# A change to a kernel

A Trainium2 kernel in raw Bass. Each change is traced through the code before it is run; then its result is given, and at the end why.

## The inputs

From the reference program:

~~~python
D_MODEL = 1024
BATCH = 1
SEQ = 512
DEPTH = 4
N_MIXERS = 4
EPS = 1e-6
D_FF = 2816
FFN_CONV = 3
D_RNN = 1280
LRU_BLOCKS = 10
LRU_BLK = D_RNN // LRU_BLOCKS
LRU_CONV = 4
LRU_C = 8.0
D_INNER = 2 * D_MODEL
SSD_HEAD_DIM = 64
SSD_HEADS = D_INNER // SSD_HEAD_DIM
SSD_GROUPS = 4
SSD_HPG = SSD_HEADS // SSD_GROUPS
SSD_STATE = 128
SSD_CONV = 4
SSD_CHUNK = 128
SSD_GN = SSD_GROUPS * SSD_STATE
SSD_CONV_DIM = D_INNER + 2 * SSD_GN
SSD_IN = D_INNER + SSD_CONV_DIM + SSD_HEADS
SWA_HEAD_DIM = 64
SWA_Q_HEADS = D_MODEL // SWA_HEAD_DIM
SWA_KV_HEADS = 4
SWA_GQA = SWA_Q_HEADS // SWA_KV_HEADS
SWA_IN = (SWA_Q_HEADS + 2 * SWA_KV_HEADS) * SWA_HEAD_DIM
WINDOW = 128
SWA_BLOCK = 128
ROPE_THETA = 500000.0
ROT_DIM = SWA_HEAD_DIM // 4
HGRN_EXPAND = 128
HGRN_HEADS = D_MODEL // HGRN_EXPAND
HGRN_DK = HGRN_EXPAND
HGRN_DV = D_MODEL // HGRN_HEADS
HGRN_FD = HGRN_HEADS * HGRN_DK
HGRN_IN = 2 * HGRN_FD + 2 * D_MODEL
HGRN_CHUNK = 64
N_LRU = (DEPTH + 3) // 4
~~~

The reference program's inputs, by name, type and shape:

~~~text
x: float32 [1, 512, 1024]
mix_norm: float32 [4, 1024]
ffn_norm: float32 [4, 1024]
ffn_w_up: float32 [4, 1024, 5632]
ffn_conv_w: float32 [4, 3, 5632]
ffn_conv_b: float32 [4, 5632]
ffn_w_down: float32 [4, 2816, 1024]
lru_w_in: float32 [1, 1024, 2560]
lru_conv_w: float32 [1, 4, 1280]
lru_conv_b: float32 [1, 1280]
lru_w_gate: float32 [1, 10, 128, 256]
lru_b_gate: float32 [1, 10, 256]
lru_lambda: float32 [1, 1280]
lru_w_out: float32 [1, 1280, 1024]
ssd_w_in: float32 [1, 1024, 5152]
ssd_conv_w: float32 [1, 4, 3072]
ssd_conv_b: float32 [1, 3072]
ssd_dt_bias: float32 [1, 32]
ssd_a_log: float32 [1, 32]
ssd_d: float32 [1, 32]
ssd_norm: float32 [1, 2048]
ssd_w_out: float32 [1, 2048, 1024]
swa_w_in: float32 [1, 1024, 1536]
swa_q_norm: float32 [1, 64]
swa_k_norm: float32 [1, 64]
swa_sinks: float32 [1, 16]
swa_w_out: float32 [1, 1024, 1024]
hgrn_w_in: float32 [1, 1024, 4096]
hgrn_norm: float32 [1, 128]
hgrn_w_out: float32 [1, 1024, 1024]
hgrn_lower_bounds: float32 [4, 1024]
~~~

## The kernel

This version passes the check below. Parts that the changes do not touch are left out, as marked.

~~~python
from contextlib import ExitStack
import numpy as np
import concourse.bass as bass
from concourse import mybir
ALU = mybir.AluOpType
ACT = mybir.ActivationFunctionType
AX = mybir.AxisListType
F32 = mybir.dt.float32
BF16 = mybir.dt.bfloat16
F32R = mybir.dt.float32r
I32 = mybir.dt.int32
P = 128
S = 512
D = 1024
DT = D // P
DEPTH = 4
EPS = 1e-6
FF_T = 2816 // P
LRU_T = 1280 // P
LRU_C = 8.0
SSD_T = 2048 // P
SSD_G = 4
SSD_TG = SSD_T // SSD_G
# ... lines 24 to 26 left out
HG_H = 8
RING = 4
PANEL = DT * P
PIECE = 2 * P
# ... lines 31 to 40 stand in the diff
def out_words(job):
    words = {out_panel(job, o, i): (k1 - k0) * P for o in range(DT) for i, (k0, k1) in enumerate(OUT_PARTS[job])}
    return [words[i] for i in range(len(words))]
MIXER_IN = (("lru", 2 * LRU_T), ("ssd", 1 + 10 * SSD_G), ("swa", 12), ("hgrn", 4 * HG_H))
# ... lines 45 to 50 left out
PARAMS = {}
def _columns():
    at = 0
# ... lines 54 to 66 left out
def _constants():
    at = 0
# ... lines 69 to 75 left out
class Core:
    def __init__(self, nc, ctx, dram):
# ... lines 78 to 83 left out
        self.w1 = sb("w_big", [P, RING, PANEL], F32R)
        self.w2 = sb("w_rest", [P, RING, PANEL], BF16)
        self.x1 = sb("x_big", [P, DT, S], F32R)
        self.x2 = sb("x_rest", [P, DT, S], BF16)
        self.rstd = sb("rstd", [P, S])
        self.factor = sb("inner_factor", [P, S])
        self.sq = sb("x_sq", [P, 2, S])
        self.sqsum = sb("x_sqsum", [P, S])
        self.par = sb("params", [P, NPARAM])
        self.shifted_gain = sb("shifted_gain", [P, 2 * DEPTH * DT])
        self.con = sb("consts", [P, NCONST])
        base = self._at
        self.y1 = sb("y_big", [P, SSD_T, S], F32R)
        self.y2 = sb("y_rest", [P, SSD_T, S], BF16)
        self.arena_at = self._at
# ... lines 99 to 106 stand in the diff
        self.ffn_raw = sb("ffn_raw", [P, 2, 2, S + 2])
        self.ffn_silu = sb("ffn_silu_out", [P, 2, S])
        self.ps = ctx.enter_context(nc.psum_tensor("psum", [P, 8, S], F32))
        self._sems = {}
        self.rounded, self.pads = 0, 0
        self.panel0, self.tile0, self.bank0, self.count, p, t, bank = {}, {}, {}, {}, 0, 0, 0
        for name, sizes in ORDER:
            tiles = DT if name in OUT_PARTS else len(sizes)
            if name == "swa_out":
                bank = 2
            self.panel0[name], self.tile0[name], self.bank0[name] = p, t, bank
            self.count[name] = len(sizes)
            p, t, bank = p + len(sizes), t + tiles, (bank + tiles) % 4
    def sb(self, name, shape, dt=F32):
        size = int(np.prod(shape[1:])) * (2 if dt == BF16 else 4)
# ... lines 122 to 129 stand in the diff
        return self._sems[name]
    def p(self, name, i=0):
        a, n = PARAMS[name]
        assert i < n if isinstance(i, int) else True
        return self.par[:, bass.ds(i + a, 1)]
# ... lines 135 to 139 left out
    def bank(self, job, i):
        return (self.bank0[job] + i) % 4
    def free(self, job, i):
        return self.tile0[job] + i + 1
    def evicted(self, job, i):
        return 4 + self.tile0[job] + i + 1
    def split(self, job, i):
        return self.panel0[job] + i + 1
    def used(self, job, i):
        return self.panel0[job] + i + 1
def weights_sync(sp, k, n):
    job, i, words = PANELS[n]
    if n >= RING:
        sp.wait_ge(k.s("panel_split"), n - RING + 1)
    sp.dma_start(k.w[:, n % RING, 0:words], k.dram[job][i][:, 0:words]).then_inc(k.s(f"panel_landed{n % RING}"), 16)
def round_until(act, k, last):
    while k.rounded <= min(last, len(PANELS) - 1):
        n = k.rounded
        slot, lo, words = n % RING, PANEL // 2 if n == 0 else 0, PANELS[n][2]
        if n >= RING:
            act.wait_ge(k.s("panel_used"), n - RING + 1)
        act.wait_ge(k.s(f"panel_landed{slot}"), 16 * (n // RING + 1))
        act.activation(k.w1[:, slot, lo:words], k.w[:, slot, lo:words], ACT.Copy, scale=(SHIFT - 1) / SHIFT
                       ).then_inc(k.s("panel_big"), 1)
        k.rounded += 1
def round_ahead(act, k, job, i):
    round_until(act, k, k.panel0[job] + i + RING)
def weights_gpsimd(pool, k, n):
    slot, lo, words = n % RING, PANEL // 2 if n == 0 else 0, PANELS[n][2]
    pool.wait_ge(k.s("panel_big"), n + 2)
    for at in range(lo, words, PIECE):
# ... lines 171 to 188 stand in the diff
                   ).then_inc(k.s("panel_big"), 1)
def first_rest(dve, k):
    half = PANEL // 2
# ... lines 192 to 200 stand in the diff
    for q in range(k0, k1):
        if fresh is not None:
            pe.wait_ge(k.s("x_hi"), DT * fresh + q + 1)
        pe.matmul(out, k.w1[:, slot, q * m:(q + 1) * m], k.x1[:, q, :], start=q == 0, stop=False)
def in_rest(pe, k, job, i, k0=0, k1=DT, m=P, fresh=None, bank=None):
    slot = k.slot(job, i)
    out = k.ps[0:m, k.bank(job, i) if bank is None else bank, :]
    for q in range(k0, k1):
        if fresh is not None:
            pe.wait_ge(k.s("x_split"), DT * fresh + q + 1)
        mm = pe.matmul(out, k.w2[:, slot, q * m:(q + 1) * m], k.x2[:, q, :], start=False, stop=q == DT - 1)
    if k1 == DT:
        mm.then_inc(k.s("panel_used"), 1)
def in_tile(pe, k, job, i, k0=0, k1=DT, m=P, fresh=None, bank=None):
    in_big(pe, k, job, i, k0, k1, m, fresh, bank)
    pe.wait_ge(k.s("panel_split"), k.split(job, i))
    in_rest(pe, k, job, i, k0, k1, m, fresh, bank)
def in_begin(pe, k, job, i):
    pe.wait_ge(k.s("panel_big"), k.split(job, i) + 1)
    pe.wait_ge(k.s("banks_free"), k.free(job, i))
def out_steps(pe, k, job, o, k0, k1, y1, y2):
    out, kt = k.ps[:, k.bank(job, o), :], OUT_PARTS[job][-1][1]
    for part, (p0, p1) in enumerate(OUT_PARTS[job]):
# ... lines 224 to 241 left out
def gain(k, c, o, n=1):
    a = PARAMS["ffn_norm" if c % 2 else "mix_norm"][0] + DT * (c // 2) + o
    return k.par[:, a:a + n]
# ... lines 245 to 249 left out
def residual_scalar(act, k, c, job):
    for o in range(DT):
        at = DT * c + o
        if job is not None:
            last = out_panel(job, o, len(OUT_PARTS[job]) - 1)
            round_ahead(act, k, job, last - 1)
            act.wait_ge(k.s("banks_free"), k.evicted(job, o))
# ... lines 257 to 262 stand in the diff
            act.wait_ge(k.s("x_split"), DT * c + o - 1)
        act.activation(k.ps[:, 5 + o % 2, :], k.x[:, o, :], ACT.Identity, scale=gain(k, c, o)
                       ).then_inc(k.s("x_scaled"), 1)
        if o >= 3:
            act.wait_ge(k.s("sq_summed"), (DT - 1) * c + o - 2)
        act.activation(k.sq[:, o % 2, :] if o else k.ps[:, 7, :], k.x[:, o, :], ACT.Square
                       ).then_inc(k.s("x_squared"), 1)
# ... lines 270 to 284 stand in the diff
        return
    dve.wait_ge(k.s("x_squared"), DT * c + o + 1)
    if o > 1:
        dve.wait_ge(k.s("sq_summed"), (DT - 1) * c + o - 1)
    dve.tensor_tensor(k.ps[:, 7, :] if o < DT - 1 else k.sqsum[:, :], k.sq[:, o % 2, :], k.ps[:, 7, :], ALU.add
                      ).then_inc(k.s("sq_summed"), 1)
def split_x(dve, k, c, o):
    dve.wait_ge(k.s("x_hi"), DT * c + o + 1)
# ... lines 293 to 309 stand in the diff
        add_to_residual(dve, k, job, o)
        if c is not None:
            split_x(dve, k, c, o)
            sum_squares(dve, k, c, o)
def add_to_residual(dve, k, job, o):
    dve.wait_ge(k.s("panel_used"), k.used(job, out_panel(job, o, len(OUT_PARTS[job]) - 1)))
    x = k.x[:, o, :]
    dve.scalar_tensor_tensor(x, k.ps[:, k.bank(job, o), :], SHIFT, x, ALU.mult, ALU.add
                             ).then_inc(k.s("banks_free"), 1)
def inverse_root(act, k, out, mean, name, n, shift=1.0):
    act.activation(out, mean, ACT.Ln, bias=k.p("eps" if shift == 1.0 else "eps_shifted"), scale=shift ** -2
                   ).then_inc(k.s(name + "_log"), 1)
    act.wait_ge(k.s(name + "_log"), n)
    act.activation(out, out, ACT.Exp, scale=-0.5).then_inc(k.s(name), 1)
# ... lines 324 to 334 left out
def norm_tensor(pe, k, c):
    if c == 0:
        pe.wait_ge(k.s("consts_landed"), 16)
    pe.wait_ge(k.s("sq_summed"), (DT - 1) * (c + 1))
    pe.matmul(k.ps[:, 4, :], k.c("mean"), k.sqsum[:, :], start=True, stop=True
              ).then_inc(k.s("norm_summed"), 1)
class Chain:
    def __init__(self, eng, k, name):
        self.eng, self.k, self.name, self.n = eng, k, name, 0
    def __call__(self, ins):
        self.n += 1
        ins.then_inc(self.k.s(self.name), 1)
        self.eng.wait_ge(self.k.s(self.name), self.n)
class Arena:
    def __init__(self, k, at=0):
        self.k, self.at = k, at
    def take(self, *shape, dt=F32):
        n = int(np.prod(shape))
        words = n if dt != BF16 else (n + 1) // 2
        v = self.k.arena[:, self.at:self.at + words]
        self.at += words
        assert self.at <= self.k.arena.shape[1], self.at
        if dt != F32:
            v = v.bitcast(dt)
        if len(shape) == 1:
            return v
        names = "abcd"[:len(shape)]
        return v.rearrange("p (%s) -> p %s" % (" ".join(names), " ".join(names)),
                           **{n: s for n, s in zip(names, shape)})
# ... lines 364 to 368 left out
    job = f"up{l}"
    for i in range(2 * FF_T):
        in_begin(pe, k, job, i)
        in_tile(pe, k, job, i, fresh=None if i else 2 * l + 1)
        if i == 0:
            norm_tensor(pe, k, 2 * l + 1)
    job, early = f"dn{l}", OUT_EARLY[f"dn{l}"]
# ... lines 376 to 381 left out
def ffn_scalar(act, k, l):
    n, job = FF_T * l, f"up{l}"
    def biased(j, half, out, signal):
        act.wait_ge(k.s("banks_free"), k.evicted(job, up_panel(j, half)))
        act.activation(out, k.ffn_raw[:, j % 2, half, 2:], ACT.Identity,
                       bias=k.p("ffn_conv_b", j + (l * 2 * FF_T + half * FF_T)),
                       scale=k.p("ffn_conv_w", j + ((l * 3 + 2) * 2 * FF_T + half * FF_T))
                       ).then_inc(k.s(signal), 1)
    def high(j):
        act.wait_ge(k.s("ffn_gated"), n + j + 1)
        act.activation(k.g1[:, j, :], k.ps[:, lin_bank(j), :], ACT.Copy, scale=1 / SHIFT
                       ).then_inc(k.s("ffn_hi"), 1)
# ... lines 394 to 410 left out
def ffn_vector(dve, k, l):
# ... lines 412 to 415 left out
        job, i = f"up{l}", up_panel(j, half)
# ... lines 417 to 421 left out
        for tap in (1, 0):
# ... lines 423 to 427 left out
    def gate(j):
        out = k.ps[:, lin_bank(j), :]
        taps(j, 0, out, "ffn_lin_biased", "ffn_lin_tapped")
        dve.wait_ge(k.s("ffn_lin_tapped"), 2 * (n + j + 1))
        dve.wait_ge(k.s("ffn_silu"), n + j + 1)
        dve.tensor_tensor(out, out, k.ffn_silu[:, j % 2, :], ALU.mult).then_inc(k.s("ffn_gated"), 1)
    def rest(j):
        dve.wait_ge(k.s("ffn_hi"), n + j + 1)
        dve.scalar_tensor_tensor(k.g2[:, j, :], k.g1[:, j, :].bitcast(F32), 1 - SHIFT, k.ps[:, lin_bank(j), :],
                                 ALU.mult, ALU.add).then_inc(k.s("g_split"), 1)
    for j in range(FF_T):
# ... lines 439 to 443 left out
        if j:
            rest(j - 1)
    gate(FF_T - 1)
    rest(FF_T - 1)
# ... lines 448 to 457 stand in the diff
    chained(dve.tensor_tensor(z, e, z, ALU.mult))
    chained(dve.tensor_tensor(e, z, z, ALU.mult))
    chained(dve.tensor_scalar(size, e, 1.0 / 17, None, ALU.mult))
    for odd in (15, 13, 11, 9, 7, 5, 3):
        chained(dve.scalar_tensor_tensor(size, size, 1.0 / odd, e, ALU.add, ALU.mult))
    chained(dve.scalar_tensor_tensor(size, size, 1.0, z, ALU.add, ALU.mult))
    chained(dve.scalar_tensor_tensor(out, size, 2.0, out, ALU.mult, ALU.add))
# ... lines 465 to 653 stand in the diff
    def __init__(self, k):
        a = Arena(k)
        self.x = k.y.rearrange("p (g t) s -> p g t s", t=SSD_TG)
# ... lines 657 to 660 left out
        self.raw = a.take(2, S + 3)
# ... lines 662 to 675 left out
        self.dtx, self.size, self.e, self.q = (k.y[:, SSD_TG + n, :] for n in range(4))
# ... lines 677 to 682 left out
SSD_EARLY_ORDER = [(o, q) for o in range(SSD_EARLY) for q in range(SSD_T // 2)]
SSD_EARLY_ORDER += [(o, q) for o in range(SSD_EARLY) for q in range(SSD_T // 2, SSD_EARLY_K)]
def ssd_events():
    ev = [("dt", 0, 0)]
    last = None
    for g in range(SSD_G):
        for i in range(10):
# ... lines 690 to 701 left out
            last = (g, i)
# ... lines 703 to 722 left out
def ssd_tensor(pe, k):
    b = SsdBuffers(k)
    job = "ssd_in"
# ... lines 726 to 728 left out
        in_tile(pe, k, job, 0, m=SSD_ROWS, fresh=2)
# ... lines 730 to 740 left out
            out_steps(pe, k, "ssd_out", o, q, q + 1, k.y1, k.y2)
# ... lines 742 to 758 left out
        pe.wait_ge(k.s("banks_free"), k.evicted(job, ssd_tile(g, 5)))
# ... lines 760 to 786 left out
    def seg(g, r):
# ... lines 788 to 794 left out
        bank = 5 + r % 2
# ... lines 796 to 850 left out
def ssd_scalar(act, k):
# ... lines 852 to 866 left out
    def conv(g, i):
        act.wait_ge(k.s("ssd_raw"), 10 * g + i + 1)
        if i < 6:
            ch = ssd_channel(g, i)
            act.activation(ssd_conv(k, g, i), b.raw[:, i % 2, 3:], ACT.Identity, bias=k.p("ssd_conv_b", ch),
                           scale=k.p("ssd_conv_w", 3 * 24 + ch)).then_inc(k.s("ssd_biased"), 1)
# ... lines 873 to 894 left out
    def out(g, r):
        if r % 2:
# ... lines 897 to 900 left out
            act.activation(k.sq[:, t % 2, :], b.x[:, g, r // 2, :], ACT.Square,
                           scale=mean_scale(SSD_TG * P)).then_inc(k.s("ssd_sq"), 1)
# ... lines 903 to 910 left out
    def early(g, n):
        used = [at for at, (o, q) in enumerate(SSD_EARLY_ORDER) if q in (7, 15) and at < 3 * n]
# ... lines 913 to 919 left out
def ssd_vector(dve, k):
    b = SsdBuffers(k)
    job = "ssd_in"
    R = slice(0, SSD_ROWS)
    pad(dve, k, b.raw[:, :, 0:3])
    norm_vector(dve, k, 2)
    def dt(g, i):
# ... lines 927 to 930 left out
        dve.wait_ge(k.s("panel_used"), k.used(job, 0))
        dve.tensor_tensor(b.dtx[R], k.ps[R, k.bank(job, 0), :], k.rstd[R], ALU.mult
                          ).then_inc(k.s("banks_free"), 1)
        dve.wait_ge(k.s("banks_free"), k.evicted(job, 0))
# ... lines 935 to 941 stand in the diff
        chain(dve.tensor_tensor_scan(b.dtx[R], b.start[R], b.size[R], 0.0, ALU.mult, ALU.add))
        hi, mid = b.e[R].bitcast(BF16)[:, 0:S], b.e[R].bitcast(BF16)[:, S:2 * S]
        chain(dve.tensor_copy(hi, b.dtx[R]))
# ... lines 945 to 949 left out
        dve.tensor_scalar(b.ncs3[R], b.cs3[R], -1.0, None, ALU.mult).then_inc(k.s("ssd_cs"), 1)
# ... lines 951 to 960 left out
    def conv(g, i):
        dve.wait_ge(k.s("panel_used"), k.used(job, ssd_tile(g, i)))
        conv, ci = ssd_conv(k, g, i), 6 * g + i
# ... lines 964 to 971 left out
        for n, tap in enumerate((2, 1, 0)):
# ... lines 973 to 989 left out
    def states(g, part):
        def decay(c):
            dve.wait_ge(k.s("ssd_prev"), 5 * g + 2 * c - 1)
            dve.tensor_tensor(by_head(b.prev[:, c, :]), by_head(b.prev[:, c - 1, :]), heads_of(b.dec, c, g),
                              ALU.mult).then_inc(k.s("ssd_prev"), 1)
# ... lines 995 to 1039 left out
        dve.wait_ge(k.s("banks_free"), k.evicted(job, ssd_tile(g, 9)))
# ... lines 1041 to 1050 left out
    def finish(g, _):
# ... lines 1052 to 1061 left out
        def rest(t):
            n = SSD_TG * g + t
            dve.wait_ge(k.s("ssd_y_hi"), n + 1)
            dve.scalar_tensor_tensor(k.y2[:, n, :], k.y1[:, n, :].bitcast(F32), 1 - SHIFT, k.ps[:, finish_bank(t), :],
                                     ALU.mult, ALU.add).then_inc(k.s("ssd_y_split"), 1)
# ... lines 1067 to 1076 left out
HG_HALVES = 8
# ... lines 1078 to 1094 left out
HG_EARLY = [(HG_H * HG_HALVES + n, n // 3, n % 3 * 2, n % 3 * 2 + 2) for n in range(9)]
HG_EARLY += [(HG_H * HG_HALVES + 10, 3, a, a + 2) for a in (0, 2, 4)]
HG_EARLY += [(HG_H * HG_HALVES + 10, o, 6, HG_EARLY_K) for o in range(4)]
def hgrn_events():
    ev = []
    for slot in range((HG_H - 1) * HG_HALVES + HG_TAIL_AT + HG_TAIL):
        h, half = divmod(slot, HG_HALVES)
# ... lines 1102 to 1115 left out
    job = "hgrn_in"
    chunk = [slice(c * P, (c + 1) * P) for c in range(NC)]
    def half(h, i):
        n, part = 4 * h + i // 2, i % 2
# ... lines 1120 to 1125 left out
        _, o, k0, k1 = HG_EARLY[i]
        pe.wait_ge(k.s("hgrn_y_split"), k1)
        out_steps(pe, k, "hgrn_out", o, k0, k1, k.y1, k.y2)
# ... lines 1129 to 1186 left out
    job = "hgrn_in"
# ... lines 1188 to 1225 left out
    job = "hgrn_in"
# ... lines 1227 to 1245 left out
        which = i // 2
        n = 4 * h + which
        bank = k.bank(job, n)
# ... lines 1249 to 1256 left out
        dve.tensor_tensor(place, k.ps[:, bank, :], k.rstd[:, :], ALU.mult).then_inc(k.s("banks_free"), 1)
# ... lines 1258 to 1333 left out
        t, at = self.table, 0
# ... lines 1335 to 1337 left out
        self.raw = a.take(2, S)
# ... lines 1339 to 1344 left out
        self.mx, self.neg, self.sum, self.esink, self.inv = (a.take(2, 2, 2) for _ in range(5))
SWA_SCORE_AT = 12
SWA_EARLY = [(24, 0, 0, 2), (25, 0, 2, 4), (25, 1, 0, 2), (26, 1, 2, 4), (27, 0, 4, 5), (27, 1, 4, 5),
# ... lines 1348 to 1376 left out
    job = "swa_in"
# ... lines 1378 to 1380 left out
            pe.wait_ge(k.s("banks_free"), 4 + k.tile0[job] + max(i - 1, 0))
        half = DT // 2
# ... lines 1383 to 1386 left out
        _, o, k0, k1 = SWA_EARLY[i]
# ... lines 1388 to 1390 left out
        out_steps(pe, k, "swa_out", o, k0, k1, k.y1, k.y2)
# ... lines 1392 to 1462 left out
def swa_scalar(act, k):
    b = SwaBuffers(k)
    job = "swa_in"
# ... lines 1466 to 1493 left out
    def scale(t, m):
# ... lines 1495 to 1513 left out
def swa_vector(dve, k):
    b = SwaBuffers(k)
    job = "swa_in"
# ... lines 1517 to 1546 left out
    def score(t, m):
# ... lines 1548 to 1558 left out
        at = sink0 + 8 * (t // 4) + t % 4
# ... lines 1560 to 1565 left out
    def scale(t, m):
# ... lines 1567 to 1590 left out
def program(nc, dram, layers):
    with ExitStack() as ctx:
# ... lines 1593 to 1595 left out
        def _(sp):
            n, half = PARAMS["ffn_norm"][0], PANEL // 2
# ... lines 1598 to 1607 left out
            for j in (2, 3):
                sp.dma_start(k.w[:, j, 0:PANEL], dram["lru_in"][j]).then_inc(k.s(f"panel_landed{j}"), 16)
            sp.dma_start(LruBuffers(k).gate_w, dram["lru_gates"]).then_inc(k.s("lru_gate_landed"), 16)
            for n in range(RING, len(PANELS)):
                weights_sync(sp, k, n)
            for o in range(DT):
                sp.wait_ge(k.s("banks_free"), k.evicted(f"dn{layers[-1]}", o))
                sp.dma_start(dram["out"][:, o, :], k.x[:, o, :]).then_inc(k.s("out_stored"), 16)
            sp.wait_ge(k.s("out_stored"), 16 * DT)
        @block.gpsimd
# ... lines 1618 to 1625 stand in the diff
                MIX_TENSOR[l](pe, k)
                out_tensor(pe, k, f"{MIXER[l]}_out", f"{MIXER[l]}_y_split", OUT_BEGUN[l])
                ffn_tensor(pe, k, l)
        @block.scalar
        def _(act):
# ... lines 1631 to 1634 left out
            for l in layers:
                MIX_SCALAR[l](act, k)
                act.wait_ge(k.s("gains_shifted"), 2 * DEPTH)
# ... lines 1638 to 1642 left out
                    norm_scalar(act, k, 2 * l + 2)
        @block.vector
        def _(dve):
            dve.memset(k.rstd[:, :], 0.0).then_inc(k.s("banks_free"), 4)
# ... lines 1647 to 1655 stand in the diff
                ffn_vector(dve, k, l)
                residual_vector(dve, k, 2 * l + 2 if l != layers[-1] else None, f"dn{l}")
MIXER = ("lru", "ssd", "swa", "hgrn")
def panels(w, kt, groups):
    w = w.reshape(kt, P, -1)
    return np.stack([np.ascontiguousarray(w[:, :, g].transpose(1, 0, 2)).reshape(P, -1) for g in groups])
# ... lines 1662 to 1664 left out
    for part, (k0, k1) in enumerate(OUT_PARTS[job]):
# ... lines 1666 to 1669 left out
def span(*starts, width=P):
    return np.concatenate([np.arange(a, a + width) for a in starts])
def columns(v):
    return np.ascontiguousarray(np.asarray(v).reshape(-1, P).T)
def ssd_panels(w):
    x, B, C, dt = SSD_T * P, 2 * SSD_T * P, (2 * SSD_T + SSD_G) * P, (2 * SSD_T + 2 * SSD_G) * P
    first = panels(w, DT, [span(dt, dt, dt, width=SSD_DT)])
    first = np.pad(first, ((0, 0), (0, 0), (0, DT * P - first.shape[2])))
    groups = []
    for g in range(SSD_G):
        at = SSD_TG * P * g
# ... lines 1681 to 1686 left out
def swa_table():
# ... lines 1688 to 1704 left out
    half = (i[:, None] // 64 == i // 64) / 64
# ... lines 1706 to 1709 left out
    return np.stack(m, axis=1).astype(np.int32)
def layout(inputs):
    a = {n: np.asarray(v) for n, v in inputs.items()}
    out = {"x": a["x"][0].T.reshape(DT, P, S).transpose(1, 0, 2)}
# ... lines 1714 to 1720 stand in the diff
        "eps": np.full((P, 1), EPS, np.float32),
        "eps_shifted": np.full((P, 1), EPS / SHIFT ** 2, np.float32),
        "mix_norm": columns(a["mix_norm"]), "ffn_norm": columns(a["ffn_norm"]),
# ... lines 1724 to 1772 left out
~~~

## The check

Each version is built for the chip and then run in the instruction-level simulator with its race detector on. The run must end, and the outputs must be finite and agree with the reference within bounds. A version can fail by a data race, a semaphore race, a deadlock, NaN or inf, wrong values, a read of memory that it has not written, or a refusal by the build. The simulator fills memory that was never written with NaN and refuses most reads of bytes that still belong to an earlier tile.

## Change 1, to the kernel above

~~~diff
--- before.py
+++ after.py
@@ -31,10 +31,10 @@
 SHIFT = 512.0
 def parts(bounds):
     return list(zip(bounds, bounds[1:]))
-OUT_PARTS = {"lru_out": parts((0, 5, 10)), "ssd_out": parts((0, 8, 16)), "swa_out": parts((0, 8)),
+OUT_PARTS = {"lru_out": parts((0, 8, 10)), "ssd_out": parts((0, 8, 16)), "swa_out": parts((0, 8)),
              "hgrn_out": parts((0, 8))}
 OUT_PARTS.update({f"dn{l}": parts((0, 8, 15, 22)) for l in range(DEPTH)})
-OUT_EARLY = {"lru_out": 2, "ssd_out": 4, "swa_out": 2, "hgrn_out": 4, **{f"dn{l}": 2 for l in range(DEPTH)}}
+OUT_EARLY = {"lru_out": 4, "ssd_out": 4, "swa_out": 2, "hgrn_out": 4, **{f"dn{l}": 2 for l in range(DEPTH)}}
 def out_panel(job, o, part):
     early, n = OUT_EARLY[job], len(OUT_PARTS[job])
     return part * early + o if o < early else n * o + part
@@ -99,8 +99,6 @@
         self.arena = sb("arena", [P, (SBUF_END - self._at) // 4])
         self._at = base
         self.y = sb("y_plain", [P, SSD_T, S])
-        self.lru_gate_big = self.over_arena("lru_gate_big", LRU_PAIRS_AT, [P, LRU_T * 256], F32R)
-        self.lru_conv_big = self.over_arena("lru_conv_big", LRU_PAIRS_AT + LRU_T * 256, [P, 2, S], F32R)
         self._at = base
         self.g1 = sb("g_big", [P, FF_T, S], F32R)
         self.g2 = sb("g_rest", [P, FF_T, S], BF16)
@@ -122,8 +120,6 @@
         at = self._at
         self._at = (at + size + 31) // 32 * 32
         return self.nc.alloc_sbuf_tensor_at(name, shape, dt, offset=at)
-    def over_arena(self, name, word, shape, dt):
-        return self.nc.alloc_sbuf_tensor_at(name, shape, dt, offset=self.arena_at + 4 * word)
     def s(self, name):
         if name not in self._sems:
             self._sems[name] = self._ctx.enter_context(self.nc.semaphore(name))
@@ -171,18 +167,6 @@
         a = slice(at, min(at + PIECE, words))
         rest = pool.tensor_tensor(k.w2[:, slot, a], k.w[:, slot, a], k.w1[:, slot, a].bitcast(F32), ALU.subtract)
     rest.then_inc(k.s("panel_split"), 1)
-def gate_weights_scalar(act, k, part):
-    b = LruBuffers(k)
-    a = b.gate_parts[part]
-    act.wait_ge(k.s("lru_gate_landed"), 16)
-    act.activation(b.gate_big[:, a], b.gate_w[:, a], ACT.Copy, scale=(SHIFT - 1) / SHIFT
-                   ).then_inc(k.s("lru_gate_big"), 1)
-def gate_weights_gpsimd(pool, k, part):
-    b = LruBuffers(k)
-    a = b.gate_parts[part]
-    pool.wait_ge(k.s("lru_gate_big"), part + 1)
-    pool.tensor_tensor(b.gate_rest[:, a], b.gate_w[:, a], b.gate_big[:, a].bitcast(F32), ALU.subtract
-                       ).then_inc(k.s("lru_gate_w"), 1)
 def first_round(act, k):
     act.wait_ge(k.s("first_landed"), 16)
     act.activation(k.w1[:, 0, 0:PANEL // 2], k.w[:, 0, 0:PANEL // 2], ACT.Copy, scale=(SHIFT - 1) / SHIFT
@@ -192,9 +176,6 @@
     dve.wait_ge(k.s("panel_big"), 1)
     dve.tensor_tensor(k.w2[:, 0, 0:half], k.w[:, 0, 0:half], k.w1[:, 0, 0:half].bitcast(F32), ALU.subtract
                       ).then_inc(k.s("first_rest"), 1)
-def paired(pe, out, w_big, w_rest, a_big, a_rest, start, stop):
-    pe.matmul(out, w_big, a_big, start=start, stop=False)
-    return pe.matmul(out, w_rest, a_rest, start=False, stop=stop)
 def in_big(pe, k, job, i, k0=0, k1=DT, m=P, fresh=None, bank=None):
     slot = k.slot(job, i)
     out = k.ps[0:m, k.bank(job, i) if bank is None else bank, :]
@@ -257,6 +238,8 @@
             round_ahead(act, k, job, last)
         else:
             act.wait_ge(k.s(f"x{o}_landed"), 16)
+            if o == 2:
+                round_until(act, k, 0)
         act.activation(k.x1[:, o, :], k.x[:, o, :], ACT.Identity, scale=k.shifted_gain[:, at:at + 1]
                        ).then_inc(k.s("x_hi"), 1)
         if o >= 2:
@@ -270,15 +253,8 @@
 def first_scalar(act, k):
     act.wait_ge(k.s("gains_landed"), 16)
     first_round(act, k)
-    for o in range(DT):
-        act.wait_ge(k.s("x_scaled"), o + 1)
-        act.activation(k.x1[:, o, :], k.ps[:, 5 + o % 2, :], ACT.Copy, scale=1 / SHIFT).then_inc(k.s("x_hi"), 1)
-        if o >= 3:
-            act.wait_ge(k.s("sq_summed"), o - 2)
-        act.activation(k.sq[:, o % 2, :] if o else k.ps[:, 7, :], k.x[:, o, :], ACT.Square
-                       ).then_inc(k.s("x_squared"), 1)
-        if o == 1:
-            round_until(act, k, 0)
+    act.wait_ge(k.s("gains_shifted"), 1)
+    residual_scalar(act, k, 0, None)
     round_until(act, k, 2)
 def sum_squares(dve, k, c, o):
     if o == 0:
@@ -293,17 +269,16 @@
     dve.wait_ge(k.s("x_scaled"), DT * c + o + 1)
     dve.scalar_tensor_tensor(k.x2[:, o, :], k.x1[:, o, :].bitcast(F32), 1 - SHIFT, k.ps[:, 5 + o % 2, :],
                              ALU.mult, ALU.add).then_inc(k.s("x_split"), 1)
+def shift_gain(dve, k, c):
+    dve.tensor_scalar(k.shifted_gain[:, DT * c:DT * (c + 1)], gain(k, c, 0, DT), 1 / SHIFT, None, ALU.mult
+                      ).then_inc(k.s("gains_shifted"), 1)
 def first_vector(dve, k):
     dve.wait_ge(k.s("gains_landed"), 16)
+    shift_gain(dve, k, 0)
     for o in range(DT):
-        dve.wait_ge(k.s(f"x{o}_landed"), 16)
-        if o >= 2:
-            dve.wait_ge(k.s("x_split"), o - 1)
-        dve.tensor_scalar(k.ps[:, 5 + o % 2, :], k.x[:, o, :], gain(k, 0, o), None, ALU.mult
-                          ).then_inc(k.s("x_scaled"), 1)
+        split_x(dve, k, 0, o)
         if o == 0:
             first_rest(dve, k)
-        split_x(dve, k, 0, o)
         sum_squares(dve, k, 0, o)
 def residual_vector(dve, k, c, job):
     for o in range(DT):
@@ -448,10 +423,10 @@
 def softplus_scalar(act, k, name, n_abs, e):
     act.wait_ge(k.s(name), 2)
     act.activation(e, n_abs, ACT.Exp, scale=-1.0).then_inc(k.s(name + "_exp"), 1)
-def softplus_vector(dve, k, name, x, size, e, z, out):
-    chained = Chain(dve, k, name)
+def softplus_begin(dve, chained, x, size, out):
     chained(dve.tensor_scalar(out, x, 0.0, None, ALU.max))
     chained(dve.scalar_tensor_tensor(size, x, -1.0, x, ALU.mult, ALU.max))
+def softplus_end(dve, k, name, chained, size, e, z, out):
     dve.wait_ge(k.s(name + "_exp"), 1)
     chained(dve.tensor_scalar(z, e, 2.0, None, ALU.add))
     chained(dve.reciprocal(z, z))
@@ -465,189 +440,258 @@
 class LruBuffers:
     def __init__(self, k):
         a = Arena(k)
-        self.gate = a.take(2, S)
-        self.inner = a.take(2, S)
+        self.gate = a.take(4, S)
         self.raw = a.take(2, S + 3)
-        self.tanh_r, self.tanh_i, self.a, self.th, self.s, self.wu, self.h = (a.take(S) for _ in range(7))
+        self.conv, self.a, self.th, self.root = (a.take(2, S) for _ in range(4))
         self.half_rate = a.take(LRU_T)
         self.neg_half_rate = a.take(LRU_T)
         self.half_bias = a.take(2 * LRU_T)
         self.nlam, self.t0, self.t1, self.t2, self.t3 = (a.take(LRU_T) for _ in range(5))
         self.gate_w = a.take(LRU_T * 256)
-        self.gate_rest = a.take(LRU_T * 256, dt=BF16)
-        self.conv_rest = a.take(2, S, dt=BF16)
-        self.gate_big, self.conv_big = k.lru_gate_big, k.lru_conv_big
-        assert a.at <= LRU_PAIRS_AT
-        self.gate_parts = (slice(0, 512), slice(512, LRU_T * 256))
-LRU_PAIRS_AT = 11136
 GELU_A = float(np.sqrt(2.0 / np.pi))
 GELU_B = GELU_A * 0.044715
-LRU_BEGUN = 7
-def conv_bank(u):
-    return 7 if u else 4
+LRU_BEGUN = 8
+def raw_tile(j):
+    return 4 * (j // 2) + j % 2
+def gate_tile(j):
+    return raw_tile(j) + 2
+def r_bank(k, j):
+    return k.ps[:, 4 if j % 2 else 5, :]
+def i_bank(k, j):
+    return k.ps[:, 7 if j % 2 else 6, :]
 def lru_tensor(pe, k):
     b = LruBuffers(k)
-    job, T = "lru_in", LRU_T
-    def project(j):
-        for i in (2 * j, 2 * j + 1):
-            if i:
-                in_begin(pe, k, job, i)
-                in_tile(pe, k, job, i)
-                continue
-            pe.wait_ge(k.s("panel_big"), 1)
-            pe.wait_ge(k.s("banks_free"), k.free(job, 0))
-            in_big(pe, k, job, 0, 0, DT // 2, fresh=0)
-            pe.wait_ge(k.s("panel_big"), k.split(job, 0) + 1)
-            in_big(pe, k, job, 0, DT // 2, DT, fresh=0)
-            pe.wait_ge(k.s("first_rest"), 1)
-            in_rest(pe, k, job, 0, 0, DT // 2, fresh=0)
-            pe.wait_ge(k.s("panel_split"), k.split(job, 0))
-            in_rest(pe, k, job, 0, DT // 2, DT, fresh=0)
-            norm_tensor(pe, k, 0)
+    job = "lru_in"
+    def first():
+        pe.wait_ge(k.s("panel_big"), 1)
+        pe.wait_ge(k.s("banks_free"), k.free(job, 0))
+        in_big(pe, k, job, 0, 0, DT // 2, fresh=0)
+        pe.wait_ge(k.s("panel_big"), k.split(job, 0) + 1)
+        in_big(pe, k, job, 0, DT // 2, DT, fresh=0)
+        pe.wait_ge(k.s("first_rest"), 1)
+        in_rest(pe, k, job, 0, 0, DT // 2, fresh=0)
+        pe.wait_ge(k.s("panel_split"), k.split(job, 0))
+        in_rest(pe, k, job, 0, DT // 2, DT, fresh=0)
+        norm_tensor(pe, k, 0)
+    def project(i):
+        in_begin(pe, k, job, i)
+        in_tile(pe, k, job, i)
     def gates(j):
-        pe.wait_ge(k.s("lru_conv_split"), j + 1)
+        pe.wait_ge(k.s("banks_free"), k.evicted(job, raw_tile(j)))
+        if j == 0:
+            pe.wait_ge(k.s("lru_gate_landed"), 16)
+        if j >= 2:
+            pe.wait_ge(k.s("lru_y_split"), j - 1)
+        at = j * 2 * P
+        pe.matmul(r_bank(k, j), b.gate_w[:, at:at + P], b.conv[:, j % 2, :], start=True, stop=True
+                  ).then_inc(k.s("lru_r_done"), 1)
+        pe.matmul(i_bank(k, j), b.gate_w[:, at + P:at + 2 * P], b.conv[:, j % 2, :], start=True, stop=True
+                  ).then_inc(k.s("lru_i_done"), 1)
+    for j in range(0, LRU_T, 2):
         if j:
-            pe.wait_ge(k.s("lru_gates_read"), j * 2)
-            pe.wait_ge(k.s("lru_s"), j)
-        if j in (0, 2):
-            pe.wait_ge(k.s("lru_gate_w"), 1 + j // 2)
-        for half in range(2):
-            a = slice(j * 256 + half * P, j * 256 + (half + 1) * P)
-            paired(pe, k.ps[:, 5 + half, :], b.gate_big[:, a], b.gate_rest[:, a],
-                   b.conv_big[:, j % 2, :], b.conv_rest[:, j % 2, :], True, True
-                   ).then_inc(k.s("lru_i_done" if half else "lru_r_done"), 1)
-    project(0)
-    project(1)
-    gates(0)
-    for j in range(2, T):
-        project(j)
-        gates(j - 1)
+            project(raw_tile(j))
+        else:
+            first()
+        project(raw_tile(j + 1))
+        project(gate_tile(j))
+        gates(j)
+        project(gate_tile(j + 1))
+        gates(j + 1)
     pe.wait_ge(k.s("lru_y_split"), LRU_BEGUN)
-    out_steps(pe, k, "lru_out", 0, 0, LRU_BEGUN, k.y1, k.y2)
-    gates(T - 1)
-    out_steps(pe, k, "lru_out", 1, 0, LRU_BEGUN, k.y1, k.y2)
+    for o in range(OUT_EARLY["lru_out"]):
+        out_steps(pe, k, "lru_out", o, 0, LRU_BEGUN, k.y1, k.y2)
 def lru_scalar(act, k):
     b = LruBuffers(k)
     job = "lru_in"
+    def bias(j):
+        act.wait_ge(k.s("lru_raw"), j + 1)
+        act.activation(k.ps[:, k.bank(job, raw_tile(j)), :], b.raw[:, j % 2, 3:], ACT.Identity,
+                       bias=k.p("lru_conv_b", j), scale=k.p("lru_conv_w", j + 3 * LRU_T)
+                       ).then_inc(k.s("lru_biased"), 1)
+        round_ahead(act, k, job, raw_tile(j))
+    def square(j):
+        act.wait_ge(k.s("lru_gate"), j + 1)
+        act.activation(k.ps[:, k.bank(job, gate_tile(j)), :], b.gate[:, j % 4, :], ACT.Square,
+                       scale=float(np.sqrt(GELU_B))).then_inc(k.s("lru_gate_sq"), 1)
+    def gelu(j):
+        act.wait_ge(k.s("lru_inner"), j + 1)
+        inner = k.ps[:, k.bank(job, gate_tile(j)), :]
+        act.activation(inner, inner, ACT.Tanh).then_inc(k.s("lru_gate_tanh"), 1)
+    def gates(j):
+        r, i, u = r_bank(k, j), i_bank(k, j), j % 2
+        act.wait_ge(k.s("lru_r_done"), j + 1)
+        act.activation(r, r, ACT.Tanh, bias=b.half_bias[:, bass.ds(j, 1)], scale=0.5).then_inc(k.s("lru_gates_read"), 1)
+        act.wait_ge(k.s("lru_i_done"), j + 1)
+        act.activation(i, i, ACT.Tanh, bias=b.half_bias[:, bass.ds(j + LRU_T, 1)], scale=0.5
+                       ).then_inc(k.s("lru_gates_read"), 1)
+    def decay(j):
+        r, u = r_bank(k, j), j % 2
+        rate, neg = b.half_rate[:, bass.ds(j, 1)], b.neg_half_rate[:, bass.ds(j, 1)]
+        act.wait_ge(k.s("lru_gates_read"), 2 * j + 1)
+        if j >= 2:
+            act.wait_ge(k.s("lru_y"), 3 * (j - 2) + 2)
+        act.activation(b.a[:, u, :], r, ACT.Exp, bias=rate, scale=rate).then_inc(k.s("lru_decay"), 1)
+        if j >= 2:
+            act.wait_ge(k.s("lru_s"), j - 1)
+        act.activation(b.th[:, u, :], r, ACT.Tanh, bias=neg, scale=neg).then_inc(k.s("lru_decay"), 1)
+    def square_decay(j):
+        act.wait_ge(k.s("lru_decay"), 3 * j + 2)
+        act.activation(r_bank(k, j), b.a[:, j % 2, :], ACT.Square).then_inc(k.s("lru_decay"), 1)
+    def root(j):
+        act.wait_ge(k.s("lru_s"), j + 2)
+        act.activation(b.root[:, :, :], b.root[:, :, :], ACT.Sqrt, scale=0.25).then_inc(k.s("lru_root"), 1)
+    def high(j):
+        act.wait_ge(k.s("lru_y"), 3 * j + 3)
+        act.activation(k.y1[:, j, :], r_bank(k, j), ACT.Copy, scale=1 / SHIFT).then_inc(k.s("lru_y_hi"), 1)
     softplus_scalar(act, k, "lru_softplus", b.t0, b.t1)
-    def decay(j):
-        act.wait_ge(k.s("lru_r_done"), j + 1)
-        act.activation(b.tanh_r, k.ps[:, 5, :], ACT.Tanh, bias=b.half_bias[:, bass.ds(j, 1)], scale=0.5 * SHIFT
-                       ).then_inc(k.s("lru_gates_read"), 1)
-        act.wait_ge(k.s("lru_i_done"), j + 1)
-        act.activation(b.tanh_i, k.ps[:, 6, :], ACT.Tanh, bias=b.half_bias[:, bass.ds(j + LRU_T, 1)],
-                       scale=0.5 * SHIFT).then_inc(k.s("lru_gates_read"), 1)
-        act.wait_ge(k.s("lru_gates_read"), j * 2 + 1)
-        rate, neg = b.half_rate[:, bass.ds(j, 1)], b.neg_half_rate[:, bass.ds(j, 1)]
-        act.activation(b.a, b.tanh_r, ACT.Exp, bias=rate, scale=rate).then_inc(k.s("lru_decay"), 1)
-        act.activation(b.th, b.tanh_r, ACT.Tanh, bias=neg, scale=neg).then_inc(k.s("lru_decay"), 1)
-        act.wait_ge(k.s("lru_decay"), j * 3 + 1)
-        act.activation(k.ps[:, 5, :], b.a, ACT.Square).then_inc(k.s("lru_decay"), 1)
-    def unit(j, u, conv, rec):
-        if conv:
-            act.wait_ge(k.s("banks_free"), k.evicted(job, 2 * j))
-            act.activation(b.inner[:, u, :], b.gate[:, u, :], ACT.Square).then_inc(k.s("lru_gate_sq"), 1)
-            act.wait_ge(k.s("banks_free"), k.evicted(job, 2 * j + 1))
-            if j >= 2:
-                act.wait_ge(k.s("lru_y_split"), j - 1)
-            act.activation(k.ps[:, conv_bank(u), :], b.raw[:, u, 3:], ACT.Identity, bias=k.p("lru_conv_b", j),
-                           scale=k.p("lru_conv_w", j + 3 * LRU_T)).then_inc(k.s("lru_biased"), 1)
-            if j == 0:
-                gate_weights_scalar(act, k, 0)
-            round_ahead(act, k, job, 2 * j + 1)
-            if j == 0:
-                gate_weights_scalar(act, k, 1)
-        else:
-            round_ahead(act, k, "lru_out", 0)
-        if rec:
-            decay(j - 1)
-        if conv:
-            act.wait_ge(k.s("lru_inner"), j * 2 + 2)
-            act.activation(b.inner[:, u, :], b.inner[:, u, :], ACT.Tanh).then_inc(k.s("lru_gate_tanh"), 1)
-            act.wait_ge(k.s("lru_tapped"), j * 3 + 3)
-            act.activation(b.conv_big[:, u, :], k.ps[:, conv_bank(u), :], ACT.Copy, scale=1 / SHIFT
-                           ).then_inc(k.s("lru_conv_hi"), 1)
-        if rec:
-            r = j - 1
-            act.wait_ge(k.s("lru_s"), r + 1)
-            act.activation(b.s, b.s, ACT.Sqrt).then_inc(k.s("lru_root"), 1)
-            act.wait_ge(k.s("lru_y"), r * 3 + 3)
-            act.activation(k.y1[:, r, :], k.ps[:, conv_bank(1 - u), :], ACT.Copy, scale=1 / SHIFT
-                           ).then_inc(k.s("lru_y_hi"), 1)
+    round_until(act, k, 3)
     act.wait_ge(k.s("lru_constants"), 3)
-    unit(0, 0, True, False)
-    for j in range(1, LRU_T):
-        unit(j, j % 2, True, True)
-    unit(LRU_T, LRU_T % 2, False, True)
+    for j in range(0, LRU_T, 2):
+        if j:
+            root(j - 2)
+        bias(j)
+        if j:
+            high(j - 2)
+        bias(j + 1)
+        if j:
+            high(j - 1)
+        square(j)
+        round_ahead(act, k, job, gate_tile(j))
+        gates(j)
+        gelu(j)
+        decay(j)
+        square(j + 1)
+        square_decay(j)
+        round_ahead(act, k, job, gate_tile(j + 1))
+        gelu(j + 1)
+        gates(j + 1)
+        decay(j + 1)
+        square_decay(j + 1)
+    last = LRU_T - 2
+    root(last)
+    high(last)
+    high(last + 1)
 def lru_vector(dve, k):
     b = LruBuffers(k)
     job = "lru_in"
+    def raw(j):
+        dve.wait_ge(k.s("panel_used"), k.used(job, raw_tile(j)))
+        if j >= 2:
+            dve.wait_ge(k.s("banks_free"), k.evicted(job, raw_tile(j - 2)))
+        dve.tensor_tensor(b.raw[:, j % 2, 3:], k.ps[:, k.bank(job, raw_tile(j)), :], k.rstd[:, :], ALU.mult
+                          ).then_inc(k.s("lru_raw"), 1)
+    def tap(j, n):
+        conv, at = k.ps[:, k.bank(job, raw_tile(j)), :], 2 - n
+        if n == 0:
+            dve.wait_ge(k.s("lru_biased"), j + 1)
+        else:
+            dve.wait_ge(k.s("lru_tapped"), 2 * j + n)
+        if n == 2 and j >= 2:
+            dve.wait_ge(k.s("lru_gated"), j - 1)
+        dve.scalar_tensor_tensor(b.conv[:, j % 2, :] if n == 2 else conv, b.raw[:, j % 2, at:at + S],
+                                 k.p("lru_conv_w", j + at * LRU_T), conv, ALU.mult, ALU.add
+                                 ).then_inc(k.s("banks_free" if n == 2 else "lru_tapped"), 1)
+    def gate(j):
+        dve.wait_ge(k.s("panel_used"), k.used(job, gate_tile(j)))
+        if j >= 4:
+            dve.wait_ge(k.s("lru_y"), 3 * (j - 4) + 3)
+        dve.tensor_tensor(b.gate[:, j % 4, :], k.ps[:, k.bank(job, gate_tile(j)), :], k.rstd[:, :], ALU.mult
+                          ).then_inc(k.s("lru_gate"), 1)
+    def inner(j):
+        dve.wait_ge(k.s("lru_gate_sq"), j + 1)
+        bank = k.ps[:, k.bank(job, gate_tile(j)), :]
+        dve.scalar_tensor_tensor(bank, bank, GELU_A, b.gate[:, j % 4, :], ALU.add, ALU.mult
+                                 ).then_inc(k.s("lru_inner"), 1)
+    def gelu(j):
+        dve.wait_ge(k.s("lru_gate_tanh"), j + 1)
+        dve.scalar_tensor_tensor(b.gate[:, j % 4, :], k.ps[:, k.bank(job, gate_tile(j)), :], 1.0, b.gate[:, j % 4, :],
+                                 ALU.add, ALU.mult).then_inc(k.s("banks_free"), 1)
+    def kept(j):
+        dve.wait_ge(k.s("lru_decay"), 3 * j + 3)
+        if j >= 2:
+            dve.wait_ge(k.s("lru_y"), 3 * (j - 2) + 1)
+        dve.scalar_tensor_tensor(b.root[:, j % 2, :], r_bank(k, j), 1.0, b.th[:, j % 2, :], ALU.add, ALU.mult
+                                 ).then_inc(k.s("lru_s"), 1)
+    def gated(j):
+        dve.wait_ge(k.s("lru_gates_read"), 2 * j + 2)
+        i = i_bank(k, j)
+        dve.scalar_tensor_tensor(i, i, 1.0, b.conv[:, j % 2, :], ALU.add, ALU.mult).then_inc(k.s("lru_gated"), 1)
+    def rooted(j):
+        dve.wait_ge(k.s("lru_root"), j // 2 + 1)
+        dve.wait_ge(k.s("lru_gated"), j + 1)
+        i = i_bank(k, j)
+        dve.tensor_tensor(i, i, b.root[:, j % 2, :], ALU.mult).then_inc(k.s("lru_y"), 1)
+    def scan(j):
+        dve.wait_ge(k.s("lru_y"), 3 * j + 1)
+        dve.tensor_tensor_scan(r_bank(k, j), b.a[:, j % 2, :], i_bank(k, j), 0.0, ALU.mult, ALU.add
+                               ).then_inc(k.s("lru_y"), 1)
+    def joined(j):
+        dve.wait_ge(k.s("lru_y"), 3 * j + 2)
+        dve.wait_ge(k.s("banks_free"), k.evicted(job, gate_tile(j)))
+        y = r_bank(k, j)
+        dve.scalar_tensor_tensor(y, b.gate[:, j % 4, :], 0.5, y, ALU.mult, ALU.mult).then_inc(k.s("lru_y"), 1)
+    def rest(j):
+        dve.wait_ge(k.s("lru_y_hi"), j + 1)
+        dve.scalar_tensor_tensor(k.y2[:, j, :], k.y1[:, j, :].bitcast(F32), 1 - SHIFT, r_bank(k, j), ALU.mult, ALU.add
+                                 ).then_inc(k.s("lru_y_split"), 1)
     dve.tensor_scalar(b.nlam, k.par[:, PARAMS["lru_lambda"][0]:PARAMS["lru_lambda"][0] + LRU_T], -1.0, None,
                       ALU.mult).then_inc(k.s("lru_nlam"), 1)
     dve.wait_ge(k.s("lru_nlam"), 1)
-    softplus_vector(dve, k, "lru_softplus", b.nlam, b.t0, b.t1, b.t2, b.t3)
-    dve.tensor_scalar(b.half_rate, b.t3, -LRU_C / 2, None, ALU.mult).then_inc(k.s("lru_constants"), 1)
-    dve.tensor_scalar(b.neg_half_rate, b.t3, LRU_C / 2, None, ALU.mult).then_inc(k.s("lru_constants"), 1)
+    softplus = Chain(dve, k, "lru_softplus")
+    softplus_begin(dve, softplus, b.nlam, b.t0, b.t3)
     bias0 = PARAMS["lru_b_gate"][0]
     dve.tensor_scalar(b.half_bias, k.par[:, bias0:bias0 + 2 * LRU_T], 0.5, None, ALU.mult
                       ).then_inc(k.s("lru_constants"), 1)
     pad(dve, k, b.raw[:, :, 0:3])
     norm_vector(dve, k, 0)
-    def unit(j, u, here, rec):
-        r, v = j - 1, 1 - u
-        conv, past = k.ps[:, conv_bank(u), :], k.ps[:, conv_bank(v), :]
-        if here:
-            dve.wait_ge(k.s("panel_used"), k.used(job, 2 * j))
-            dve.tensor_tensor(b.gate[:, u, :], k.ps[:, k.bank(job, 2 * j), :], k.rstd[:, :], ALU.mult
-                              ).then_inc(k.s("banks_free"), 1)
-            dve.wait_ge(k.s("panel_used"), k.used(job, 2 * j + 1))
-            dve.tensor_tensor(b.raw[:, u, 3:], k.ps[:, k.bank(job, 2 * j + 1), :], k.rstd[:, :], ALU.mult
-                              ).then_inc(k.s("banks_free"), 1)
-            dve.wait_ge(k.s("lru_gate_sq"), j + 1)
-            dve.tensor_scalar(b.inner[:, u, :], b.inner[:, u, :], GELU_B, GELU_A, ALU.mult, ALU.add
-                              ).then_inc(k.s("lru_inner"), 1)
-            dve.wait_ge(k.s("lru_inner"), j * 2 + 1)
-            dve.tensor_tensor(b.inner[:, u, :], b.inner[:, u, :], b.gate[:, u, :], ALU.mult
-                              ).then_inc(k.s("lru_inner"), 1)
-            dve.wait_ge(k.s("lru_biased"), j + 1)
-            for n, tap in enumerate((2, 1, 0)):
-                if n:
-                    dve.wait_ge(k.s("lru_tapped"), j * 3 + n)
-                dve.scalar_tensor_tensor(conv, b.raw[:, u, tap:tap + S],
-                                         k.p("lru_conv_w", j + tap * LRU_T), conv, ALU.mult, ALU.add).then_inc(k.s("lru_tapped"), 1)
-        if rec:
-            dve.wait_ge(k.s("lru_decay"), r * 3 + 3)
-            dve.scalar_tensor_tensor(b.s, k.ps[:, 5, :], 1.0, b.th, ALU.add, ALU.mult).then_inc(k.s("lru_s"), 1)
-            dve.wait_ge(k.s("lru_gates_read"), r * 2 + 2)
-            dve.scalar_tensor_tensor(b.wu, b.tanh_i, 1.0, past, ALU.add, ALU.mult).then_inc(k.s("lru_gated"), 1)
-        if here:
-            dve.wait_ge(k.s("lru_tapped"), j * 3 + 3)
-            dve.wait_ge(k.s("lru_conv_hi"), j + 1)
-            dve.scalar_tensor_tensor(b.conv_rest[:, u, :], b.conv_big[:, u, :].bitcast(F32), 1 - SHIFT, conv,
-                                     ALU.mult, ALU.add).then_inc(k.s("lru_conv_split"), 1)
-        if rec:
-            dve.wait_ge(k.s("lru_gated"), r + 1)
-            dve.wait_ge(k.s("lru_root"), r + 1)
-            dve.scalar_tensor_tensor(b.wu, b.wu, 0.5, b.s, ALU.mult, ALU.mult).then_inc(k.s("lru_y"), 1)
-            dve.wait_ge(k.s("lru_y"), r * 3 + 1)
-            dve.tensor_tensor_scan(b.h, b.a, b.wu, 0.0, ALU.mult, ALU.add).then_inc(k.s("lru_y"), 1)
-        if here:
-            dve.wait_ge(k.s("lru_gate_tanh"), j + 1)
-            dve.scalar_tensor_tensor(b.gate[:, u, :], b.inner[:, u, :], 1.0, b.gate[:, u, :],
-                                     ALU.add, ALU.mult).then_inc(k.s("lru_gelu"), 1)
-        if rec:
-            dve.wait_ge(k.s("lru_y"), r * 3 + 2)
-            dve.wait_ge(k.s("lru_gelu"), r + 1)
-            dve.scalar_tensor_tensor(past, b.gate[:, v, :], 0.5, b.h, ALU.mult, ALU.mult
-                                     ).then_inc(k.s("lru_y"), 1)
-            dve.wait_ge(k.s("lru_y"), r * 3 + 3)
-            dve.wait_ge(k.s("lru_y_hi"), r + 1)
-            dve.scalar_tensor_tensor(k.y2[:, r, :], k.y1[:, r, :].bitcast(F32), 1 - SHIFT, past, ALU.mult, ALU.add
-                                     ).then_inc(k.s("lru_y_split"), 1)
-    unit(0, 0, True, False)
-    for j in range(1, LRU_T):
-        unit(j, j % 2, True, True)
-    unit(LRU_T, LRU_T % 2, False, True)
+    for j in range(0, LRU_T + 2, 2):
+        old, new = j >= 2, j < LRU_T
+        if old:
+            kept(j - 1)
+            gated(j - 1)
+        if new:
+            raw(j)
+        if j == 0:
+            softplus_end(dve, k, "lru_softplus", softplus, b.t0, b.t1, b.t2, b.t3)
+            dve.tensor_scalar(b.half_rate, b.t3, -LRU_C / 2, None, ALU.mult).then_inc(k.s("lru_constants"), 1)
+            dve.tensor_scalar(b.neg_half_rate, b.t3, LRU_C / 2, None, ALU.mult).then_inc(k.s("lru_constants"), 1)
+        if old:
+            rooted(j - 2)
+        if new:
+            tap(j, 0)
+        if old:
+            scan(j - 2)
+        if new:
+            tap(j, 1)
+        if old:
+            joined(j - 2)
+            rooted(j - 1)
+        if new:
+            tap(j, 2)
+        if old:
+            scan(j - 1)
+        if new:
+            raw(j + 1)
+        if old:
+            rest(j - 2)
+        if new:
+            tap(j + 1, 0)
+        if old:
+            joined(j - 1)
+        if new:
+            tap(j + 1, 1)
+            tap(j + 1, 2)
+        if old:
+            rest(j - 1)
+        if new:
+            gate(j)
+            inner(j)
+            gelu(j)
+            kept(j)
+            gated(j)
+            gate(j + 1)
+            inner(j + 1)
+            gelu(j + 1)
 SSD_DT = 32
 SSD_ROWS = 3 * SSD_DT
 class SsdBuffers:
@@ -935,7 +979,9 @@
         dve.tensor_scalar(b.dtx[R], b.dtx[R], k.p("ssd_dt_bias")[R], None, ALU.add
                           ).then_inc(k.s("ssd_dt_raw"), 1)
         dve.wait_ge(k.s("ssd_dt_raw"), 1)
-        softplus_vector(dve, k, "ssd_softplus", b.dtx[R], b.size[R], b.e[R], b.q[R], b.dt[R])
+        softplus = Chain(dve, k, "ssd_softplus")
+        softplus_begin(dve, softplus, b.dtx[R], b.size[R], b.dt[R])
+        softplus_end(dve, k, "ssd_softplus", softplus, b.size[R], b.e[R], b.q[R], b.dt[R])
         dve.wait_ge(k.s("ssd_ea"), 1)
         chain = Chain(dve, k, "ssd_chain")
         chain(dve.tensor_scalar(b.size[R], b.dt[R], b.ea, -1.0, ALU.mult, ALU.mult))
@@ -1618,8 +1664,6 @@
         def _(pool):
             for n in range(len(PANELS)):
                 weights_gpsimd(pool, k, n)
-                if n in (3, 5):
-                    gate_weights_gpsimd(pool, k, n // 5)
         @block.tensor
         def _(pe):
             for l in layers:
@@ -1647,9 +1691,8 @@
             first_vector(dve, k)
             dve.wait_ge(k.s("consts_landed"), 16)
             dve.wait_ge(k.s("params_landed"), 16)
-            for c in range(2 * DEPTH):
-                dve.tensor_scalar(k.shifted_gain[:, DT * c:DT * (c + 1)], gain(k, c, 0, DT), 1 / SHIFT, None, ALU.mult
-                                  ).then_inc(k.s("gains_shifted"), 1)
+            for c in range(1, 2 * DEPTH):
+                shift_gain(dve, k, c)
             for l in layers:
                 MIX_VECTOR[l](dve, k)
                 residual_vector(dve, k, 2 * l + 1, f"{MIXER[l]}_out")
@@ -1714,7 +1757,8 @@
     for l in range(DEPTH):
         out[f"up{l}"] = panels(a["ffn_w_up"][l], DT, [span(t * P) for j in range(FF_T) for t in (FF_T + j, j)])
         out[f"dn{l}"] = out_panels(f"dn{l}", a["ffn_w_down"][l])
-    out["lru_in"] = panels(a["lru_w_in"][0], DT, [span(t * P) for j in range(LRU_T) for t in (j, LRU_T + j)])
+    out["lru_in"] = panels(a["lru_w_in"][0], DT, [span(t * P) for j in range(0, LRU_T, 2)
+                                                    for t in (LRU_T + j, LRU_T + j + 1, j, j + 1)])
     out["lru_gates"] = a["lru_w_gate"][0].transpose(1, 0, 2).reshape(P, -1)
     out["lru_out"] = out_panels("lru_out", a["lru_w_out"][0])
     par = {
~~~

### Trace

1. Hunks in order.
- `OUT_PARTS["lru_out"]` becomes (0,8),(8,10) and its `OUT_EARLY` becomes 4.
- `over_arena`, the two F32R arena aliases, `gate_weights_*`, `paired` and their gpsimd calls are removed.
- The first norm goes through `residual_scalar(act, k, 0, None)`, with a new `shift_gain` and a new wait for `gains_shifted` 1; it touches banks 5, 6 and 7.
- Softplus is split into begin and end.
- The LRU is rewritten: buffers, `raw_tile`/`gate_tile`, banks 0-3 for projections, banks 4/5 for r, banks 6/7 for i, and semaphores `lru_raw`, `lru_gate`, `lru_tapped`, `lru_decay`, `lru_s`, `lru_y` and others.
- SSD calls begin and end back to back.
- The `lru_in` weight columns are reordered.

2. Start-up. Does ScalarE read `k.shifted_gain[:, at:at + 1]` before it is written? `first_scalar` waits `gains_shifted` 1, and `shift_gain(dve, k, 0)` gives it after `gains_landed`. The remaining loop is `range(1, 2 * DEPTH)`, seven increments, total 8, which meets `act.wait_ge(k.s("gains_shifted"), 2 * DEPTH)`. At o=2 ScalarE waits `x_split` 1. VectorE reaches that with `split_x(dve, k, 0, 0)`, which needs only x_hi 1 and x_scaled 1. `first_rest` then needs panel_big 1, given by `first_round` beforehand. The start-up proceeds.

3. Does the removal of the gate-weight split leave a reader without data? `gates(0)` on TensorE waits `lru_gate_landed` 16 and reads `b.gate_w` and `b.conv` as plain fp32, the same form as the mean matmul in `norm_tensor`. The scale changes from `0.5 * SHIFT` to 0.5, matching operands that are no longer divided by SHIFT.

4. Column order: for j=0 the panels are LRU_T+0, LRU_T+1, 0, 1. The old pair was (j, LRU_T+j), gate then raw. Hence tiles 0 and 1 are raw and 2 and 3 are gates, as `raw_tile(0)=0, raw_tile(1)=1, gate_tile(0)=2, gate_tile(1)=3` say. For j=8 the tiles are 16..19, the last of 20.

5. `banks_free` starts at 4. VectorE increments it in `tap(0,2)`, `tap(1,2)`, `gelu(0)`, `gelu(1)`: values 5, 6, 7, 8, in tile order. Tile 4 needs 5, which tile 0's release gives. The counts agree.

6. Constants. ScalarE runs `softplus_scalar`, waiting `lru_softplus` 2, which `softplus_begin` gives. It then waits `lru_constants` 3. VectorE gives `half_bias` first, passes `raw(0)`, and its `softplus_end` waits `lru_softplus_exp`, already issued on ScalarE. The third increment arrives.

7. Trip j=0, raw part. ScalarE `bias(0)` waits lru_raw 1, given by `raw(0)`. VectorE `tap(0,0)` waits lru_biased 1, `tap(0,1)` waits lru_tapped 1, `tap(0,2)` waits 2 and raises banks_free to 5. `raw(1)` gives lru_raw 2, `bias(1)` follows, and `tap(1,2)` gives 6. `round_ahead` in `bias(0)` and `bias(1)` needs panel_used 1 and 2, and TensorE has run tiles 0 and 1 by then. TensorE passes project(2), and `gates(0)` waits banks_free 5, met.

8. Trip j=0, gate part. The printed order on ScalarE is `square(0)`, `round_ahead`, `gates(0)`, `gelu(0)`, `decay(0)`, `square(1)`, `square_decay(0)`, `round_ahead`, `gelu(1)`, `gates(1)`. On VectorE it is `gate(0)`, `inner(0)`, `gelu(0)`, `kept(0)`, `gated(0)`, `gate(1)`, `inner(1)`, `gelu(1)`.
`gate(0)` raises lru_gate to 1 and `square(0)` passes. `inner(0)` passes on lru_gate_sq 1. ScalarE `gates(0)` passes on lru_r_done 1 and lru_i_done 1. `gelu(0)` passes on lru_inner 1. VectorE `gelu(0)` passes on lru_gate_tanh 1. `decay(0)` raises lru_decay to 2.

9. Can ScalarE pass `square(1)`? Its line is `act.wait_ge(k.s("lru_gate"), j + 1)`, so it needs lru_gate 2. Only `gate` increments lru_gate, once per call, and the second call is `gate(1)`. VectorE has `kept(0)` in front of it, whose first line is `dve.wait_ge(k.s("lru_decay"), 3 * j + 3)`, so lru_decay 3. `decay(0)` gave two; the third comes from `square_decay(0)`, which ScalarE issues after `square(1)`. So ScalarE at `square(1)` waits for VectorE's `gate(1)`, and VectorE at `kept(0)` waits for ScalarE's `square_decay(0)`. ScalarE's and VectorE's queues are strict FIFO, as the Trainium skill on the TensorEngine says, so neither later instruction can overtake.

10. Could another increment break the cycle? `lru_decay` is raised only in `decay` and `square_decay`, and `decay(1)` also stands behind `square(1)`. `lru_gate` has no other source. TensorE cannot help: it passes project(3) and `gates(1)` (banks_free 6, reached) and then stops at tile 4's operands or later bank waits. The cycle is closed.

11. Remaining places. Reuse of a, th, root and conv is guarded: `decay(2)` waits lru_y 2 (`scan(0)`) and lru_s 1 (`kept(0)`); `kept(2)` waits lru_y 1; `tap(2,2)` waits lru_gated 1. `lru_y` rises as rooted, scan, joined for each j in turn, so 3j+1..3j+3 are exact. `gates(2)` waits lru_y_split 1, after `rest(0)` read bank 5. In the last pair, `root(8)` waits lru_s 10, given by `kept(9)` in the extra trip j=10.

12. Is anything met earlier? Could gates(0) write bank 5 or 6 over the norm's values? Banks_free 5 comes after all of `first_vector`, which drained x_scaled. Bank 4, read for rstd, is overwritten by `gates(1)` only after `raw(1)` used rstd. Bank 7's last reader raised sq_summed, which `norm_tensor` awaited. Each new VectorE op has at most one PSUM tensor input, and every new narrow output goes to SBUF. `out_steps` is partly left out, but it is not reached.

13. Weighing: the cycle in step 9 holds on every schedule in the first LRU trip, and no earlier race or refusal shows in the printed lines. The forecast is a deadlock between ScalarE's `square(1)` and VectorE's `kept(0)`.

Verdict before the run: it deadlocks (chance of passing: 2 in 100).

### Result

The version failed with a data race.

~~~text
RaceCondition: Single-core race (core 0)
WRITE(w_panel_50) without proper synchronization with prior op READ(w_panel_50) which is DVE instruction #4, but this WRITE is only synchronized with DVE instructions through #2. The current op is SDMA packets on HWDGE queue of SP (qSPDynamicHW) engines 0,1,2,3,4,5,6,7,8,9,10,11,12,13,14,15 (#17 on engine 0).
Prior Instruction I-16661 : DVE TensorTensor wait:S[panel_big]>=1 out=[dt.bfloat16@w_rest_52_set:[[4096, 128], [1, 512]]] in=[dt.float32@w_panel_50_set:[[4096, 128], [1, 512]], dt.float32@w_big_51_set:[[4096, 128], [1, 512]]] op=AluOpType.subtract  update:S[first_rest]++1
Current Instruction I-91 :  SP DMACopy wait:S[panel_split]>=1 out=[dt.float32@w_panel_50_set:[[4096, 128], [1, 1024]]] in=[dt.float32@in_lru_in_set+524288:[[1024, 128], [1, 1024]]] queue=qSPDynamicHW mode=Copy oob_is_err=True cce_op=AluOpType.bypass single_packet=False ant_dge_precooked=True  update:S[panel_landed0]+=16
~~~

## Trying a fix

SP's DMA of panel 4 rewrites slot 0 after `panel_split` 1, while `first_rest`, DVE #4, may still read its first half. Recounted, DVE issues the memset, `shift_gain`, `split_x(0)`, `first_rest`. `panel_split` 1 comes from Pool after `panel_big` 2, from ScalarE's `round_until(act, k, 0)`. Formerly that call followed `x_scaled` 2, which DVE raised after `first_rest`. Now it stands before the `x_split` wait of o=2, knowing only `gains_shifted` 1, DVE #2. A repair must order the DMA after `first_rest`; SP's own wait does so directly, whereas `x_split` 1 would cover only #3. TensorE's `first_rest` wait already guards the later writes of `w1` and `w2`. The separate cycle of steps 9 and 10 is real and later, so `square_decay(j)` moves before `square(j + 1)`.

~~~diff
--- before.py
+++ after.py
@@ -148,4 +148,6 @@
     if n >= RING:
         sp.wait_ge(k.s("panel_split"), n - RING + 1)
+    if n == RING:
+        sp.wait_ge(k.s("first_rest"), 1)
     sp.dma_start(k.w[:, n % RING, 0:words], k.dram[job][i][:, 0:words]).then_inc(k.s(f"panel_landed{n % RING}"), 16)
 def round_until(act, k, last):
@@ -561,6 +563,6 @@
         gelu(j)
         decay(j)
+        square_decay(j)
         square(j + 1)
-        square_decay(j)
         round_ahead(act, k, job, gate_tile(j + 1))
         gelu(j + 1)
~~~

SP now waits for the very read named in the message, and `first_rest` depends only on work issued before panel 4. With the swap, ScalarE raises `lru_decay` to 3j+3 before it needs the next `lru_gate`, so `kept(j)` and then `gate(j + 1)` proceed. Counts are unchanged, and the later trips and the tail close on the printed waits. The remaining risk is a further race in the rewritten LRU or in the left-out parts of `out_steps`. Chance of passing: 85 in 100.

The patched version passed the check.

The run confirms that both edits together pass; the version was not run on a chip. The SP wait cures the race and keeps the early `round_until(act, k, 0)`, giving up only that panel 4's load may start ahead of `first_rest`. The swap takes the cycle out of the printed order, at the price of `square(j + 1)` being issued after `square_decay(j)`. No run tested either hunk alone, so the need for the swap rests on the trace.

## Why change 1 failed

The rule comes from the code: a slot's refill must be ordered after every reader of it, and in this kernel a reader whose engine does not signal the refill must be covered by another wait on the path that leads to the refill. Before the change, `act.wait_ge(k.s("x_scaled"), o + 1)` at o == 1 covered this one, because VectorE issued the operation that raises `x_scaled` to 2 after `first_rest`.

A chip could be harmed: the Trainium skill's architecture page calls unsynced concurrent access a real hazard, and an early load would put panel 4's words under panel 0's subtraction.

The trace in hindsight. Step 2 is where the fault was missed. It takes up the `x_split` 1 wait at o=2 and passes over `round_until(act, k, 0)`, which now stands before that wait. It then asked only whether the start-up proceeds. No step listed the waits lost with the removed loop or visited `weights_sync`. Following the refill's semaphore back would have shown that nothing in it includes `first_rest`. Step 12 asks whether anything is met earlier but does not look at the weight slots, and step 13's claim that no earlier race shows in the printed lines is false.

The cycle in step 9 follows from the printed code, but no run showed it: the detector stopped first, and the patched version no longer has that order.

Step 10 is imprecise about TensorE. With `banks_free` 7 after `gelu(0)` it can run through tile 6, and stops in `gates(2)`, which needs 9. The cycle is unaffected.

To carry over. When a call on the path to a buffer slot's release moves ahead of a wait, or a wait on that path is removed, trace the refill's semaphore back to each reader of the slot, above all where two engines each read one half and only one of them signals the refill.
